# A change to a kernel

A Trainium2 kernel in raw Bass. Each change is traced through the code before it is run; then its result is given, and at the end why.

## The inputs

From the reference program:

~~~python
D_MODEL = 2048
BATCH = 1
SEQ = 256
DEPTH = 1
CHUNK = 64
EPS = 1e-6
GMLP_BLOCK = 128
GMLP_WIDTH = D_MODEL // 2
GMLP_GROUPS = 8
GMLP_GROUP_DIM = GMLP_WIDTH // GMLP_GROUPS
HEAD_DIM = 64
N_Q_HEADS = 16
N_KV_HEADS = 4
GQA_GROUP = N_Q_HEADS // N_KV_HEADS
WINDOW = 128
WINDOW_CHUNKS = WINDOW // CHUNK
Q_WIDTH = N_Q_HEADS * HEAD_DIM
KV_WIDTH = N_KV_HEADS * HEAD_DIM
N_BUCKETS = 32
MAX_DISTANCE = 128
D_FF = 4 * D_MODEL
CONV_WIDTH = 3
OFF_U = 0
OFF_V = OFF_U + GMLP_WIDTH
OFF_Q = OFF_V + GMLP_WIDTH
OFF_K = OFF_Q + Q_WIDTH
OFF_KV = OFF_K + KV_WIDTH
OFF_GA = OFF_KV + KV_WIDTH
OFF_GB = OFF_GA + D_MODEL
IN_COLS = OFF_GB + D_MODEL
kernel_name = "hybrid_gmlp_swa_sink_block"
_drawn_inputs = setup_inputs
def setup_inputs(seed: int = 0) -> dict:
    key = jax.random.key(seed)
    ks = jax.random.split(key, 20)
    f32 = jnp.float32
    nrm = lambda k, shp, sc: jax.random.normal(k, shp, f32) * sc
    return {
        "x": nrm(ks[0], (BATCH, SEQ, D_MODEL), 1.0),
        "ln_pre_mix": 1.0 + nrm(ks[1], (D_MODEL,), 0.05),
        "w_in": nrm(ks[2], (D_MODEL, IN_COLS), D_MODEL ** -0.5),
        "ln_v_g": 1.0 + nrm(ks[3], (GMLP_WIDTH,), 0.05),
        "ln_v_b": nrm(ks[4], (GMLP_WIDTH,), 0.02),
        "w_spatial": nrm(ks[5], (GMLP_GROUPS, GMLP_BLOCK, GMLP_BLOCK), GMLP_BLOCK ** -0.5),
        "b_spatial": 1.0 + nrm(ks[6], (GMLP_GROUPS, GMLP_BLOCK), 0.1),
        "rel_bias": nrm(ks[7], (N_BUCKETS, N_Q_HEADS), 0.2),
        "sinks": nrm(ks[8], (N_Q_HEADS,), 0.5),
        "w_a_out": nrm(ks[9], (GMLP_WIDTH, D_MODEL), GMLP_WIDTH ** -0.5),
        "w_b_out": nrm(ks[10], (Q_WIDTH, D_MODEL), Q_WIDTH ** -0.5),
        "w_o": nrm(ks[11], (D_MODEL, D_MODEL), D_MODEL ** -0.5),
        "ln_post_mix": 1.0 + nrm(ks[12], (D_MODEL,), 0.05),
        "ln_pre_ffn": 1.0 + nrm(ks[13], (D_MODEL,), 0.05),
        "w_up": nrm(ks[14], (D_MODEL, 2 * D_FF), D_MODEL ** -0.5),
        "conv_w": nrm(ks[15], (CONV_WIDTH, 2 * D_FF), CONV_WIDTH ** -0.5),
        "w_down": nrm(ks[16], (D_FF, D_MODEL), D_FF ** -0.5),
        "ln_post_ffn": 1.0 + nrm(ks[17], (D_MODEL,), 0.05),
    }
def setup_inputs(seed=0):
    import zlib
    import numpy as np
    out = dict(_drawn_inputs(seed))
    spreads = {}
    factors = {'ln_v_b': 5.617, 'sinks': 8.0}
    for name, (base, spread) in spreads.items():
        noise = np.random.default_rng([zlib.crc32(name.encode()), seed]).standard_normal(out[name].shape)
        drawn = base * np.exp(spread * noise) if base else spread * noise
        out[name] = __import__('jax').numpy.asarray(drawn.astype(out[name].dtype))
    for name, factor in factors.items():
        out[name] = (out[name] * factor).astype(out[name].dtype)
    return out
~~~

## The kernel

This version passes the check below. Parts that the changes do not touch are left out, as marked.

~~~python
import math
from contextlib import ExitStack
import concourse.bass as bass
from concourse import mybir
ALU = mybir.AluOpType
ACT = mybir.ActivationFunctionType
AX = mybir.AxisListType
F32 = mybir.dt.float32
F32R = mybir.dt.float32r
P = 128
S = 256
T = S // P
D = 2048
KD = D // P
# ... lines 15 to 24 left out
FF = 4 * D
# ... lines 26 to 28 left out
OFF_GA = OFF_Q + QW + 2 * KVW
REL = 192
UNIT = 2048
HALF = UNIT // 2
RAW = 4
# ... lines 34 to 39 stand in the diff
N_GATE = N_U + 2 * 2 * GW // GC
N_Y = N_GATE + 2 * 2 * 2 * D // GC
N_WO = N_Y + 2 * 2 * D // GC
N_UP = N_WO + 2 * KD
N_DOWN = N_UP + 2 * 2 * 2 * FF // GC
# ... lines 45 to 49 left out
G_UP = G_Y + 2 * D // GC
G_END = G_UP + 2 * FF // GC
XPIECES = ((0, 1), (1, 2), (2, 3), (3, 4), (4, 8), (8, 16))
def block_program(nc, x, x_t, pre_gains, w_in, ln_v_g, ln_v_b, w_spatial, b_spatial, rel_bias, sinks, w_a_out, w_b_out,
                  w_o, ln_post_mix, w_up, conv_w, w_down, ln_post_ffn, bucket_onehot, out):
# ... lines 55 to 60 stand in the diff
    with ExitStack() as ctx:
        def sb(name, shape, dt=F32):
            return ctx.enter_context(nc.sbuf_tensor(name, shape, dt))
        def sem(name):
            return ctx.enter_context(nc.semaphore(name))
        raw = sb("raw", [P, RAW, UNIT])
        w_hi = sb("w_hi", [P, RING, HALF], F32R)
        w_lo_padded = sb("w_lo", [P, RING, HALF + P], F32R)
        w_lo = w_lo_padded[:, :, 0:HALF]
        w_lo_shifted = [w_lo_padded[:, slot, 2:2 + HALF] for slot in range(RING)]
# ... lines 71 to 76 stand in the diff
        relb = sb("relb", [BUCKETS, HQ])
        onehot = sb("onehot", [BUCKETS, REL])
        sink_nat = sb("sink_nat", [P, HQ])
        sink = sb("sink", [P, HQ])
        rrow = sb("rrow", [P, S])
# ... lines 82 to 126 left out
        ffT = region(4096, FF // P, S)
# ... lines 128 to 130 left out
        cval = region(20480 + 1544, 2, S)
        gelu = region(20480 + 2056, 2, S)
        yn = [region(20480, T, SW), region(4096, T, SW)]
        forms = actT[:].rearrange("p k a s -> p (k a s)")
        B1, B2, BT, BLK = 0, 512, 1536, 512
# ... lines 136 to 143 stand in the diff
        wo_s123, wo_s4 = region(23168, 3 * P), region(23552, P)
        def given(unit):
            return unit.sweep.src[:, unit.k:unit.k + 2, :].rearrange("p k s -> p (k s)")[:, P:4 * P]
        def part_of_actT(k):
            return actT[:, k:k + 2, :, :].rearrange("p k a s -> p (k a s)")
# ... lines 149 to 152 left out
        raw_landed = [sem(f"raw_landed{i}") for i in range(RAW)]
# ... lines 154 to 160 left out
        small = {k: sem(f"{k}_landed") for k in ("relb", "onehot", "gains", "convw", "ws", "sink", "bsp",
# ... lines 162 to 166 left out
        hi_ready = sem("hi_ready")
        lo_ready = sem("lo_ready")
        half_used = sem("half_used")
        copied = sem("copied")
        summed = sem("summed")
# ... lines 172 to 219 left out
        ff_done = sem("ff_done")
        form_summed = sem("form_summed")
        form_hi = sem("form_hi")
        form_lo = sem("form_lo")
        v_staged = sem("v_staged")
        u_copied = sem("u_copied")
        u_summed = sem("u_summed")
        u_rounded = sem("u_rounded")
# ... lines 228 to 233 stand in the diff
        LAST_SQ, LAST_SUM = (22, 23), (24, 25)
        WARM, WARM_OUT = 28, 29
        ROOT, RECIP = 32, 64
        MAX, TOP, SHIFT, SINKEXP, SUM, DEN, RDEN = range(7)
# ... lines 238 to 241 left out
        SUMS, HALVES_HI = 7, 5
        class Sweep:
            def __init__(self, index, start, units, sevens, src, sums, s123, s4, p_bank, behind=None):
                self.index, self.start, self.units, self.sevens = index, start, units, sevens
                self.src, self.sums, self.s123, self.s4, self.p_bank = src, sums, s123, s4, p_bank
                self.place = behind.place + 2 * (behind.units - len(behind.sevens)) if behind else 0
                self.ring_start = behind.ring_start if behind else start
                self.middle = range(sevens[0], sevens[-1] + 1)
                self.left = range(sevens[-1] + 1, units)
                self.done = (behind.done if behind else []) + [start + 2 * u + j + 1 for u in range(units)
# ... lines 252 to 261 stand in the diff
                self.sweep = sweep
                self.k = 2 * u
                self.before = sweep.start + 2 * u
                self.slot = u % RAW
                self.landed = 16 * (self.before // 2 // RAW + 1)
                sevens = [x for x in sweep.sevens if x < u]
                self.forms = FORMS[sweep.index] + len(sevens)
                self.place = sweep.place + 2 * (u - len(sevens))
                self.freed = sweep.start + 2 * (sevens[-1] + 1 if sevens else 0)
                self.seven = u in sweep.sevens
                self.first = u == sweep.sevens[0]
                self.last = u == sweep.sevens[-1]
                self.early_sums = self.first or self.seven and u - 2 not in sweep.sevens
# ... lines 275 to 280 stand in the diff
            return i // REP * REP + i % 2 * 2 + i % REP // 2
        def att_base(kv, n):
            return kv * sum(ATT) + n * ATT[0]
        block = ctx.enter_context(nc.Block())
        @block.sync
        def _(sp):
            def load(m, slot, src):
                if not (isinstance(m, int) and m == 0):
                    sp.wait_ge(lo_ready, 8 * m + (2 * slot - 6))
                dst = raw[:, slot, :].rearrange("p (k c) -> p k c", k=src.shape[1])
                sp.dma_start(dst, src).then_inc(raw_landed[slot], 16)
            def load_x(i):
                k0, k1 = XPIECES[i]
                sp.dma_start(xT[:, k0:k1, :], x_t[:, k0:k1, :]).then_inc(x_landed[i], 16)
# ... lines 295 to 297 left out
            def units_b(m, w, i, c0):
                for s in range(RAW):
                    load(m, s, w[:, bass.ds(8 * i + 2 * s, 2), c0:c0 + SW])
# ... lines 301 to 315 left out
            for s in range(RAW):
                load(1, s, w_in[:, 8 + 2 * s:10 + 2 * s, OFF_V:OFF_V + SW])
                if s == 1:
                    sp.dma_start(xn, x.rearrange("(t p) d -> p t d", p=P)).then_inc(x_rows_landed, 16)
            sp.dma_start(relb[:], rel_bias).then_inc(small["relb"], 16)
            sp.dma_start(onehot[:], bucket_onehot).then_inc(small["onehot"], 16)
            sp.dma_start(sink_nat[:], sinks.partition_broadcast(P)).then_inc(small["sink"], 16)
            sp.dma_start(wsT, w_spatial).then_inc(small["ws"], 16)
            sp.dma_start(convw[:], conv_w).then_inc(small["convw"], 16)
            sp.dma_start(lnvg, ln_v_g.partition_broadcast(P)).then_inc(small["lnvg"], 16)
            sp.dma_start(lnvb, ln_v_b.partition_broadcast(P)).then_inc(small["lnvb"], 16)
            sp.dma_start(bsp, b_spatial.partition_broadcast(P)).then_inc(small["bsp"], 16)
# ... lines 328 to 331 left out
            with sp.Fori(0, D // (2 * GC)) as i:
                for s in range(RAW):
                    load(i + N_Y // 8, s, (w_a_out, w_b_out)[s % 2][:, :, bass.ds(i * (2 * GC) + s // 2 * GC, GC)])
            for sweep in range(2):
                for i in range(KD // 8):
                    units_b(N_WO // 8 + sweep * (KD // 8) + i, w_o, i, sweep * SW)
            for s in range(RAW):
# ... lines 339 to 349 stand in the diff
                sp.dma_start(out[t * P:(t + 1) * P, c0:c1], x1[:, t, c0:c1]).then_inc(out_stored, 16)
            sp.wait_ge(out_stored, 16 * len(pieces))
        @block.gpsimd
        def _(pool):
# ... lines 354 to 366 left out
        def _(act):
            def split(m, h, fresh=False, free=None):
                if fresh and h == 2:
                    act.wait_ge(third_half_landed, 16)
                else:
                    act.wait_ge(raw_landed[h // 2], 16 * m + 16)
# ... lines 373 to 398 left out
            def split_first_rows(which, before, t):
                tokens = slice(t * P, (t + 1) * P)
# ... lines 401 to 539 left out
            def y_turn(i, first=False):
                m = i + N_Y // 8
                g = 4 * i + G_Y
                for h in range(8):
# ... lines 544 to 561 left out
                    if h == (4 if first else 3):
                        if first:
                            act.wait_ge(scaled, G_Y)
                        for off in (0, KD):
                            part = gates[:, bass.ds(4 * i + off, 4), :]
# ... lines 567 to 574 left out
            def round_given(unit):
                block = raw[:, unit.slot, :]
                act.wait_ge(raw_landed[unit.slot], unit.landed)
                act.wait_ge(half_used, unit.freed)
                act.activation(b_hi[:, B2:BT], block[:, 2 * BLK:4 * BLK], ACT.Copy).then_inc(form_hi, 1)
                act.activation(b_hi[:, B1:B2], block[:, 0:BLK], ACT.Copy).then_inc(form_hi, 1)
                act.activation(a_hi, given(unit), ACT.Copy).then_inc(form_hi, 1)
            def round_sums(unit):
                n = SUMS * unit.forms
                sums = unit.sweep.sums
                act.wait_ge(form_summed, n + 2)
                act.activation(b_hi[:, BT:BT + 2 * BLK], sums[:, 0, :], ACT.Copy).then_inc(form_hi, 1)
                act.wait_ge(form_summed, n + 6)
                act.activation(s_hi[:, 0:3 * P], unit.sweep.s123, ACT.Copy)
                act.activation(s_hi[:, 3 * P:4 * P], unit.sweep.s4, ACT.Copy).then_inc(form_hi, 1)
                act.wait_ge(form_summed, n + 7)
                act.activation(b_hi[:, BT + 2 * BLK:BT + 4 * BLK], sums[:, 1, :], ACT.Copy).then_inc(hi_ready, 2)
            def b_half(unit, j):
                slot = (unit.place + j) % RING
                act.wait_ge(half_used, unit.free_at(j))
# ... lines 595 to 606 stand in the diff
            def copy_p1(sweep):
                act.wait_ge(half_used, sweep.sevens_done)
                act.activation(sweep.sums[:, 1, 0:BLK], ps[:, sweep.p_bank, :], ACT.Copy).then_inc(u_copied, 1)
            act.wait_ge(br_lo, 4)
            for t in range(T):
# ... lines 612 to 644 left out
            act.wait_ge(half_used, N_UP)
# ... lines 646 to 661 left out
            for t in range(T):
                root(FFN_IN, t, 3 * T)
            copy_out(G_UP, 0, N_UP + 7)
            def gelu_of(it):
                act.wait_ge(conv_step, 2 * CONV * it + CONV)
# ... lines 667 to 683 stand in the diff
                act.wait_ge(u_summed, 12)
# ... lines 685 to 690 stand in the diff
                    copy_out(G_END - 1, 2, N_DOWN)
                    gelu_of(FF // GC - 1)
            act.wait_ge(ff_done, FF // GC)
            act.dma_start(gain2, ln_post_ffn.partition_broadcast(P)).then_inc(small["gain2"], 16)
            middle(down0)
# ... lines 696 to 723 left out
        def _(dve):
            def split(m, h, shifted=True):
                dve.wait_ge(hi_ready, 8 * m + (h + 1))
                lo = w_lo_shifted[h % RING] if shifted else w_lo[:, h % RING, :]
# ... lines 728 to 767 left out
            def split_first_rows(which, before, t):
                tokens = slice(t * P, (t + 1) * P)
# ... lines 770 to 876 left out
            def gate_turn(kv, n, first=False):
# ... lines 878 to 880 left out
                at = att_base(kv, n)
# ... lines 882 to 897 left out
                at = at + 1
                if not first:
                    pv_copy(kv if n else kv - 1, 1 - n)
                if n == 0:
                    dve.wait_ge(att, at)
                    dve.tensor_tensor(sc, sc, mask0.unsqueeze(1).broadcast_to([P, REP, P]), ALU.add).then_inc(att, 1)
                    at = at + 1
# ... lines 905 to 938 left out
            def branch(g, bank, c, which, is_out=False):
                done = YS * c
# ... lines 941 to 984 left out
            def two(v):
                return v.rearrange("p (b c) -> p b c", b=2)
# ... lines 987 to 990 left out
            def sum_forms(unit, done):
                n = SUMS * unit.forms
                sweep = unit.sweep
                block = raw[:, unit.slot, :]
                quarters = block.rearrange("p (a b c) -> p a b c", a=2, b=2)
                t13, t2, t4 = two(sweep.sums[:, 0, :]), sweep.sums[:, 1, 0:BLK], sweep.sums[:, 1, BLK:2 * BLK]
                b21, b22 = block[:, 2 * BLK:3 * BLK], block[:, 3 * BLK:4 * BLK]
                a11, a21 = sweep.src[:, unit.k, P:S], sweep.src[:, unit.k, 0:P]
                a12, a22 = sweep.src[:, unit.k + 1, P:S], sweep.src[:, unit.k + 1, 0:P]
                s1, s2, s3 = (sweep.s123[:, q * P:(q + 1) * P] for q in range(3))
                dve.wait_ge(lo_ready, done)
                dve.wait_ge(raw_landed[unit.slot], unit.landed)
                dve.tensor_tensor(s1, a21, a22, ALU.add).then_inc(form_summed, 1)
                dve.tensor_tensor(t13, quarters[:, :, 1, :], quarters[:, 0, :, :], ALU.subtract).then_inc(form_summed, 1)
                dve.wait_ge(form_summed, n + 1)
                dve.tensor_tensor(s2, s1, a11, ALU.subtract).then_inc(form_summed, 1)
                dve.tensor_tensor(s3, a11, a21, ALU.subtract).then_inc(form_summed, 1)
                dve.wait_ge(form_summed, n + 2)
                dve.tensor_tensor(t2, b22, sweep.sums[:, 0, 0:BLK], ALU.subtract).then_inc(form_summed, 1)
                dve.wait_ge(form_summed, n + 3)
# ... lines 1011 to 1016 stand in the diff
                n = HALVES_HI * unit.forms
                dve.wait_ge(form_hi, n + 1)
                rest(b_lo[:, B2:BT], raw[:, unit.slot, 2 * BLK:4 * BLK], b_hi[:, B2:BT]).then_inc(form_lo, 1)
                dve.wait_ge(form_hi, n + 2)
                rest(b_lo[:, B1:B2], raw[:, unit.slot, 0:BLK], b_hi[:, B1:B2]).then_inc(form_lo, 1)
                dve.wait_ge(form_hi, n + 3)
                rest(a_lo, given(unit), a_hi).then_inc(form_lo, 1)
            def rest_of_sums(unit):
                n = HALVES_HI * unit.forms
                sweep = unit.sweep
                dve.wait_ge(form_hi, n + 4)
                rest(b_lo[:, BT:BT + 2 * BLK], sweep.sums[:, 0, :], b_hi[:, BT:BT + 2 * BLK]).then_inc(form_lo, 1)
                dve.wait_ge(form_hi, n + 5)
                rest(s_lo[:, 0:3 * P], sweep.s123, s_hi[:, 0:3 * P])
                rest(s_lo[:, 3 * P:4 * P], sweep.s4, s_hi[:, 3 * P:4 * P]).then_inc(form_lo, 1)
# ... lines 1032 to 1037 stand in the diff
                rest(xs[:, slot, 1, :], unit.sweep.src[:, unit.k + j, :], xs[:, slot, 0, :])
                rest(w_lo[:, slot, :], raw[:, unit.slot, j * HALF:(j + 1) * HALF], w_hi[:, slot, :]).then_inc(lo_ready, 1)
            def middle(sweep):
                for u in sweep.middle:
                    unit, after = Unit(sweep, u), Unit(sweep, u + 1)
                    if unit.seven:
                        if not unit.early_sums:
                            sum_forms(unit, unit.before)
                        rest_of_given(unit)
                        rest_of_sums(unit)
                    else:
                        if after.early_sums:
                            sum_forms(after, unit.before)
                        b_half(unit, 0)
                        b_half(unit, 1)
            def sum_products(sweep):
                u, n = sweep.sums, 4 * sweep.index
                p5, p6, p7 = (ps[:, sweep.p_bank + q, :] for q in (1, 2, 3))
                dve.wait_ge(u_copied, sweep.index + 1)
                dve.tensor_tensor(u[:, 1, BLK:SW], p6, u[:, 1, 0:BLK], ALU.add).then_inc(u_summed, 1)
                dve.wait_ge(u_summed, n + 1)
                dve.tensor_tensor(u[:, 0, 0:BLK], p7, u[:, 1, BLK:SW], ALU.add).then_inc(u_summed, 1)
# ... lines 1060 to 1062 left out
            def add_sums(sweep, used):
                dve.wait_ge(half_used, used)
                dve.wait_ge(u_summed, 4 * sweep.index + 4)
                for t in range(T):
                    part = two(sweep.sums[:, t, :])
# ... lines 1068 to 1095 left out
            def residual(piece, t, parts=1):
# ... lines 1097 to 1102 left out
                for c0 in range(piece * XC, (piece + 1) * XC, width):
                    part = x1[:, t, c0:c0 + width]
# ... lines 1105 to 1111 left out
            def first_columns_mean(sweep_col, i, sq_count, tot_count):
                dve.wait_ge(sq_done, sq_count)
                part = stat[:, LAST_SUM[i]:LAST_SUM[i] + 1]
# ... lines 1115 to 1162 left out
            def conv(g, local, it, src, dst, tile0):
                done = CONV * local
# ... lines 1165 to 1177 left out
            def gate_half(it, first=False):
                g = 2 * it + G_UP
                if not first:
                    dve.wait_ge(conv_step, 2 * CONV * it)
                add_out(g, 0, gsum[:, :, 2:])
                if not first:
                    dve.wait_ge(gelu_done, it)
                    conv(g, 2 * it, it, gsum, cgate, 0)
            def first_gate_conv():
                dve.wait_ge(small["convw"], 16)
                dve.wait_ge(rrow_tr, 2)
                dve.tensor_copy(rrow[:], ps[:, 4, 0:S]).then_inc(rrow_done, 1)
                dve.wait_ge(rrow_done, 2)
                conv(G_UP, 0, 0, gsum, cgate, 0)
            def value_half(it, first=False):
                g = 2 * it + (G_UP + 1)
                dve.wait_ge(conv_step, 2 * CONV * it + CONV)
                add_out(g, 2, vsum[:, :, 2:])
                if not first:
                    dve.wait_ge(ff_done, it)
                conv(g, 2 * it + 1, it, vsum, cval, FF // P)
            def product(it):
# ... lines 1200 to 1209 stand in the diff
                        value_half(it - 1, first=second)
                    if h == 7:
                        gate_half(it)
                        product(it - 1)
# ... lines 1214 to 1217 left out
            def rest_of_u():
                for t in range(T):
                    dve.wait_ge(u_rounded, t + 1)
                    dve.tensor_tensor(u_lo[:, t * SW:(t + 1) * SW], yn[1][:, t, :],
                                      u_hi[:, t * SW:(t + 1) * SW].bitcast(F32), ALU.subtract).then_inc(u_rest, 1)
# ... lines 1223 to 1250 stand in the diff
            for t in range(T):
                dve.wait_ge(sq_done, 5 * T + t + 2)
                dve.tensor_tensor(yn[0][:, t, :], yn[0][:, t, :], gain2[:, 0:SW], ALU.mult).then_inc(sw_out, 1)
            def result(t, sweep, outs, c0=0, c1=SW):
                dve.wait_ge(sw_out, outs)
                part = x1[:, t, sweep * SW + c0:sweep * SW + c1]
                dve.scalar_tensor_tensor(out=part, in0=yn[sweep][:, t, c0:c1],
                                         scalar=stat[:, RECIP + FFN_OUT + t:RECIP + FFN_OUT + t + 1], in1=part,
                                         op0=ALU.mult, op1=ALU.add).then_inc(fin, 1)
# ... lines 1260 to 1275 left out
        def _(pe):
# ... lines 1277 to 1282 left out
            def half_a(m, h, k0, bank, rows_before):
                early = h < EARLY
                hi, lo = (early_hi[h], early_lo[h]) if early else (w_hi[:, h % RING, :], w_lo[:, h % RING, :])
# ... lines 1286 to 1297 left out
            def wide_of_tile(m, h, t, columns, bank, rows_before):
                tokens = slice(t * P, (t + 1) * P)
# ... lines 1300 to 1317 left out
            def pair_a(m, h0, k0, k_first, k_last, bank, lo_first=False, branch_lo=False, wide_next=False):
# ... lines 1319 to 1330 left out
                def run_lo(signal):
                    for h in (h0, h0 + 1):
# ... lines 1333 to 1335 left out
                        for i in range(4):
                            k = k0 + (h - h0) * 4 + i
                            for c in range(2):
                                last = h == h0 + 1 and i * GC + c * P == HALF - P
# ... lines 1340 to 1350 left out
            def half_b(ready, slot, bank, first, last):
                x_hi, x_lo = xs[:, slot, 0, :], xs[:, slot, 1, :]
                pe.wait_ge(lo_ready, ready)
                for t in range(T):
                    tokens = slice(t * P, (t + 1) * P)
# ... lines 1356 to 1362 left out
            def last_halves(m, between=None, products=None):
                def tile(t, h, columns):
                    tokens = slice(t * P, (t + 1) * P)
                    slot = h % RING
# ... lines 1367 to 1384 left out
            def half_v(k):
                slot = k % RING
# ... lines 1387 to 1498 left out
            with pe.Fori(1, (N_WO - N_Y) // 8) as i:
                y_turn(i)
            def b_turn(m, bank, halves, first=False, last=False):
                for h in halves:
# ... lines 1503 to 1512 stand in the diff
                    for x_part, y_part in ((0, 0), (0, 1), (1, 0)):
                        for x, y, bank, alone in products:
                            ins = pe.matmul(ps[:, bank, :], x[x_part], y[y_part],
                                            start=(unit.first and alone and x_part + y_part == 0),
                                            stop=(unit.last and alone and x_part == 1))
                    return ins
                p1 = (a_given(0), b(B1), p_bank, True)
                p2 = (a_given(2), b(B2), c_bank + 2, False)
                p3 = (a_sum(3), b(B2 + BLK), c_bank + 3, False)
                p4 = (a_given(1), b(BT + 3 * BLK), c_bank, False)
# ... lines 1523 to 1539 stand in the diff
                        ordinary(unit, 0)
                        ordinary(unit, 1)
            for h in range(2 * WO_SEVENS[0]):
                ordinary(Unit(wo_sweep, h // 2), h % 2, first=h == 0)
            pe.wait_ge(summed, G_UP)
# ... lines 1545 to 1571 left out
            narrow_early(m, 0, (0, 1), 0).then_inc(half_used, 1)
# ... lines 1573 to 1575 left out
            narrow_early(m, 1, (1,), 2).then_inc(half_used, 1)
# ... lines 1577 to 1581 left out
            with pe.Fori(1, FF // GC) as it:
                group_turn(it + N_UP // 8, 2 * it + G_UP)
            def add_products():
                pe.wait_ge(u_rest, T)
                for part in (u_hi, u_lo):
# ... lines 1587 to 1604 stand in the diff
_OUTS = [((1, S, D), "float32")]
def bucket_onehot():
    import numpy as np
    rel = np.arange(REL) - (2 * CHUNK - 1)
    exact = BUCKETS // 4
# ... lines 1610 to 1637 left out
~~~

## The check

Each version is built for the chip and then run in the instruction-level simulator with its race detector on. The run must end, and the outputs must be finite and agree with the reference within bounds. A version can fail by a data race, a semaphore race, a deadlock, NaN or inf, wrong values, a read of memory that it has not written, or a refusal by the build. The simulator fills memory that was never written with NaN and refuses most reads of bytes that still belong to an earlier tile.

## Change 1, to the kernel above

~~~diff
--- before.py
+++ after.py
@@ -34,6 +34,7 @@
 RING = 4
 GC = 256
 SW = 1024
+STORED = FF // GC - 2
 N_VSG = 0
 N_QKV = N_VSG + KD
 N_U = N_QKV + 2 * 2 * (QW + 2 * KVW) // GC
@@ -55,6 +56,7 @@
     x = x.rearrange("b s d -> (b s) d")
     out = out.rearrange("b s d -> (b s) d")
     bias_rows = nc.dram_tensor("bias_rows", (CHUNK, HQ * REL), F32, kind="Internal").ap()
+    token_forms = nc.dram_tensor("token_forms", (STORED, P, 12 * P), F32, kind="Internal").ap()
     def by_ktile(w):
         return w.rearrange("(k p) c -> p k c", p=P)
     w_in, w_a_out, w_b_out, w_o, w_up, w_down = (by_ktile(w) for w in (w_in, w_a_out, w_b_out, w_o, w_up, w_down))
@@ -71,6 +73,8 @@
         actT = sb("actT", [P, KD, 2, S], F32R)
         xs = sb("xs", [P, RING, 2, S], F32R)
         a_parts = sb("a_parts", [P, 2, 3 * P], F32R)
+        token_sums = sb("token_sums", [P, 4, P])
+        s_parts = sb("s_parts", [P, 2, 3 * P + 8 * P], F32R)
         ident = sb("ident", [P, P])
         gvec = sb("gvec", [P, 2, KD])
         convw = sb("convw", [P, 3, 2 * FF // P])
@@ -136,8 +140,9 @@
         b_hi, b_lo = forms[:, 0:7 * BLK], forms[:, 7 * BLK:14 * BLK]
         s_hi, s_lo = forms[:, 7168:7680], forms[:, 7680:8192]
         a_hi, a_lo = a_parts[:, 0, :], a_parts[:, 1, :]
-        s123 = convw[:].rearrange("p i t -> p (i t)")
-        s4 = rrow[:, 0:P]
+        staged_forms = xs[:].rearrange("p r a s -> p (r a s)")
+        st_x_hi, st_x_lo = (staged_forms[:, i * 512:(i + 1) * 512].rearrange("p (k s) -> p k s", k=2) for i in (0, 1))
+        st_s_hi, st_s_lo = (staged_forms[:, i * 512:(i + 1) * 512].rearrange("p (q s) -> p q s", q=4) for i in (2, 3))
         u_hi, u_lo, ident_r = forms[:, 0:2048], forms[:, 2048:4096], forms[:, 4096:4096 + P]
         gain2 = region(22528, D)
         wo_sums = region(19840, T, SW)
@@ -228,6 +233,12 @@
         u_rest = sem("u_rest")
         c_summed = sem("c_summed")
         fin = sem("fin")
+        tokens_summed = sem("tokens_summed")
+        tokens_hi = sem("tokens_hi")
+        tokens_lo = sem("tokens_lo")
+        token_forms_stored = sem("token_forms_stored")
+        x_lo_landed = [sem(f"x_lo_landed{i}") for i in range(RING // 2)]
+        s_parts_landed = [sem(f"s_parts_landed{i}") for i in range(2)]
         MIX_IN, LNV, MIX_OUT, FFN_IN, FFN_OUT = 0, 2, 4, 6, 8
         SWEEP_MIX, SWEEP_FFN = 10, 14
         ZSUM, ZNEG = 18, 20
@@ -252,10 +263,10 @@
                                                                if u not in sevens for j in range(2)]
                 self.sevens_done = start + 2 * sevens[-1] + 2
         WO_SEVENS = (3, 5)
-        DOWN_SEVENS = [(4, 6, 9, 11, 14, 16, 19, 21, 24, 26, 29), (4, 6, 9, 11, 13, 16, 18, 21, 23, 26, 28)]
+        DOWN_SEVENS = [tuple(range(4, 30, 2))] * 2
         wo_sweep = Sweep(0, N_WO, KD // 2, WO_SEVENS, gates, wo_sums, wo_s123, wo_s4, 0)
-        down0 = Sweep(1, N_DOWN, FF // P // 2, DOWN_SEVENS[0], ffT, yn[0], s123, s4, 0)
-        down1 = Sweep(2, N_DOWN + FF // P, FF // P // 2, DOWN_SEVENS[1], ffT, yn[1], s123, s4, 4, behind=down0)
+        down0 = Sweep(1, N_DOWN, FF // P // 2, DOWN_SEVENS[0], ffT, yn[0], None, None, 0)
+        down1 = Sweep(2, N_DOWN + FF // P, FF // P // 2, DOWN_SEVENS[1], ffT, yn[1], None, None, 4, behind=down0)
         FORMS = (0, len(WO_SEVENS), len(WO_SEVENS) + len(DOWN_SEVENS[0]))
         class Unit:
             def __init__(self, sweep, u):
@@ -275,6 +286,20 @@
             def free_at(self, j):
                 place = self.place + j
                 return self.sweep.done[place - RING] if place >= RING else self.sweep.ring_start + place - RING + 1
+        WO_SUMS, WO_HALVES, DOWN_SUMS, DOWN_HI, DOWN_LO = SUMS * FORMS[1], HALVES_HI * FORMS[1], 3, 4, 3
+        class DownUnit(Unit):
+            def __init__(self, sweep, u):
+                super().__init__(sweep, u)
+                self.stored = RAW <= u < STORED
+                n = self.forms - FORMS[1]
+                self.summed, self.hi, self.lo = WO_SUMS + DOWN_SUMS * n, WO_HALVES + DOWN_HI * n, WO_HALVES + DOWN_LO * n
+                self.part, self.part_landed = n % 2, 16 * (n // 2 + 1)
+                used = [w.start + 2 * v + 2 for w in (down0, down1) for v in w.sevens]
+                self.part_free = used[n - 2]
+                self.pair = self.place % RING // 2
+                before = [Unit(w, v) for w in (down0, down1)[:sweep.index] for v in range(RAW, STORED)
+                          if v not in w.sevens and (w is not sweep or v < u)]
+                self.x_lo_at = 16 * (1 + sum(v.place % RING // 2 == self.pair for v in before))
         CONV = 6
         YS = 3
         def head_at(i):
@@ -339,11 +364,40 @@
                 sp.wait_ge(lo_ready, N_UP + 2 * s - 6)
                 both = w_up[:, 4 * s:4 * s + 4, :].rearrange("p k (g c) -> p g k c", g=2)[:, :, :, 0:GC]
                 sp.dma_start(raw[:, s, :].rearrange("p (g k c) -> p g k c", g=2, k=4), both).then_inc(raw_landed[s], 16)
-            with sp.Fori(1, FF // GC) as i:
+            def store_token_forms(u):
+                sp.wait_ge(tokens_lo, u + 1)
+                sp.dma_start(token_forms[bass.ds(u, 1), :, :].rearrange("o p c -> p (o c)"), staged_forms[:, 4 * P:16 * P].bitcast(F32))\
+                  .then_inc(token_forms_stored, 16)
+            for i in (1, 2):
                 units_a(i + N_UP // 8, w_up, i * GC, i * GC + FF)
-            for sweep in range(2):
-                with sp.Fori(0, FF // P // 8) as i:
-                    units_b(i + (N_DOWN // 8 + sweep * (FF // P // 8)), w_down, i, sweep * SW)
+            with sp.Fori(3, FF // GC) as i:
+                for s in range(RAW):
+                    if s == 3:
+                        store_token_forms(i - 3)
+                    load(i + N_UP // 8, s, w_up[:, s % 2 * 8:s % 2 * 8 + 8, bass.ds(i * GC + s // 2 * FF, GC)])
+            def load_token_forms(unit):
+                parts = token_forms[unit.k // 2, :, :]
+                if unit.seven:
+                    if unit.part_landed > 16:
+                        sp.wait_ge(half_used, unit.part_free)
+                    sp.dma_start(s_parts[:, unit.part, :].bitcast(F32), parts[:, P:12 * P]).then_inc(s_parts_landed[unit.part], 16)
+                else:
+                    sp.wait_ge(half_used, unit.free_at(1))
+                    sp.dma_start(xs[:, 2 * unit.pair:2 * unit.pair + 2, 1, :].bitcast(F32),
+                                 parts[:, 0:4 * P].rearrange("p (k s) -> p k s", k=2)).then_inc(x_lo_landed[unit.pair], 16)
+            for sweep in (down0, down1):
+                for u in range(sweep.units):
+                    unit = DownUnit(sweep, u)
+                    sp.wait_ge(lo_ready, unit.before - 6)
+                    sp.dma_start(raw[:, unit.slot, :].rearrange("p (k c) -> p k c", k=2),
+                                 w_down[:, unit.k:unit.k + 2, (sweep.index - 1) * SW:sweep.index * SW])\
+                      .then_inc(raw_landed[unit.slot], 16)
+                    if sweep is down0 and u == 2:
+                        store_token_forms(STORED - 1)
+                    if sweep is down0 and u == RAW:
+                        sp.wait_ge(token_forms_stored, 16 * STORED)
+                    if RAW <= u - 1 < STORED:
+                        load_token_forms(DownUnit(sweep, u - 1))
             pieces = [(0, 0, SW), (0, SW, D)] + [(1, c, c + SW // 2) for c in range(0, D, SW // 2)]
             for i, (t, c0, c1) in enumerate(pieces):
                 sp.wait_ge(fin, i + 1)
@@ -595,12 +649,21 @@
                 act.activation(xs[:, slot, 0, :], unit.sweep.src[:, unit.k + j, :], ACT.Copy)
                 act.wait_ge(raw_landed[unit.slot], unit.landed)
                 act.activation(w_hi[:, slot, :], raw[:, unit.slot, j * HALF:(j + 1) * HALF], ACT.Copy).then_inc(hi_ready, 1)
+            def round_block_sums(unit):
+                sums = unit.sweep.sums
+                act.wait_ge(form_summed, unit.summed + 1)
+                act.activation(b_hi[:, BT:BT + 2 * BLK], sums[:, 0, :], ACT.Copy).then_inc(form_hi, 1)
+                act.wait_ge(form_summed, unit.summed + 3)
+                act.activation(b_hi[:, BT + 2 * BLK:BT + 4 * BLK], sums[:, 1, :], ACT.Copy).then_inc(hi_ready, 2)
             def middle(sweep):
                 for u in sweep.middle:
                     unit = Unit(sweep, u)
                     if unit.seven:
                         round_given(unit)
-                        round_sums(unit)
+                        if sweep is wo_sweep:
+                            round_sums(unit)
+                        else:
+                            round_block_sums(DownUnit(sweep, u))
                     else:
                         b_half(unit, 0)
                         b_half(unit, 1)
@@ -667,17 +730,27 @@
                 if not (isinstance(it, int) and it == 0):
                     act.wait_ge(ff_done, it)
                 act.activation(gelu, cgate, ACT.Gelu_apprx_tanh).then_inc(gelu_done, 1)
-            def up_turn(it):
+            def round_tokens(it, first):
+                act.wait_ge(ff_done, it - 1)
+                if not first:
+                    act.wait_ge(token_forms_stored, 16 * it - 32)
+                act.activation(st_x_hi, ffT[:, bass.ds(2 * it - 4, 2), :], ACT.Copy).then_inc(tokens_hi, 1)
+                act.wait_ge(tokens_summed, 4 * it - 4)
+                act.activation(st_s_hi, token_sums[:], ACT.Copy).then_inc(tokens_hi, 1)
+            def up_turn(it, forms=True, first_forms=False):
                 m = it + N_UP // 8
                 for h in range(8):
                     split(m, h)
+                    if forms and h == 2:
+                        round_tokens(it, first_forms)
                     if h == 3:
                         copy_out(2 * it + (G_UP - 1), 2, 8 * m)
                         gelu_of(it - 1)
                     if h == 7:
                         copy_out(2 * it + G_UP, 0, 8 * m + 4)
-            up_turn(1)
-            with act.Fori(2, FF // GC) as it:
+            up_turn(1, forms=False)
+            up_turn(2, first_forms=True)
+            with act.Fori(3, FF // GC) as it:
                 up_turn(it)
             def round_u():
                 act.activation(ident_r, ident[:], ACT.Copy)
@@ -685,6 +758,7 @@
                 for t in range(T):
                     act.activation(u_hi[:, t * SW:(t + 1) * SW], yn[1][:, t, :], ACT.Copy).then_inc(u_rounded, 1)
             act.wait_ge(ff_done, 4)
+            act.wait_ge(token_forms_stored, 16 * STORED)
             for h in range(8):
                 b_half(Unit(down0, h // 2), h % 2)
                 if h == 3:
@@ -1011,6 +1085,20 @@
                 dve.tensor_tensor(sweep.s4, a12, s2, ALU.subtract).then_inc(form_summed, 1)
                 dve.wait_ge(form_summed, n + 5)
                 dve.tensor_tensor(t4, b21, t2, ALU.subtract).then_inc(form_summed, 1)
+            def sum_blocks(unit, done):
+                sums = unit.sweep.sums
+                block = raw[:, unit.slot, :]
+                quarters = block.rearrange("p (a b c) -> p a b c", a=2, b=2)
+                t2, t4 = sums[:, 1, 0:BLK], sums[:, 1, BLK:2 * BLK]
+                b21, b22 = block[:, 2 * BLK:3 * BLK], block[:, 3 * BLK:4 * BLK]
+                dve.wait_ge(lo_ready, done)
+                dve.wait_ge(raw_landed[unit.slot], unit.landed)
+                dve.tensor_tensor(two(sums[:, 0, :]), quarters[:, :, 1, :], quarters[:, 0, :, :], ALU.subtract)\
+                   .then_inc(form_summed, 1)
+                dve.wait_ge(form_summed, unit.summed + 1)
+                dve.tensor_tensor(t2, b22, sums[:, 0, 0:BLK], ALU.subtract).then_inc(form_summed, 1)
+                dve.wait_ge(form_summed, unit.summed + 2)
+                dve.tensor_tensor(t4, b21, t2, ALU.subtract).then_inc(form_summed, 1)
             def rest(lo, full, hi):
                 return dve.tensor_tensor(lo, full, hi.bitcast(F32), ALU.subtract)
             def rest_of_given(unit):
@@ -1032,6 +1120,33 @@
                 dve.wait_ge(hi_ready, unit.before + 2)
                 rest(b_lo[:, BT + 2 * BLK:BT + 4 * BLK], sweep.sums[:, 1, :], b_hi[:, BT + 2 * BLK:BT + 4 * BLK])\
                     .then_inc(lo_ready, 2)
+            def rest_of_given_blocks(unit):
+                dve.wait_ge(form_hi, unit.hi + 1)
+                rest(b_lo[:, B2:BT], raw[:, unit.slot, 2 * BLK:4 * BLK], b_hi[:, B2:BT]).then_inc(form_lo, 1)
+                dve.wait_ge(form_hi, unit.hi + 2)
+                rest(b_lo[:, B1:B2], raw[:, unit.slot, 0:BLK], b_hi[:, B1:B2]).then_inc(form_lo, 1)
+            def rest_of_block_sums(unit):
+                sums = unit.sweep.sums
+                dve.wait_ge(form_hi, unit.hi + 4)
+                rest(b_lo[:, BT:BT + 2 * BLK], sums[:, 0, :], b_hi[:, BT:BT + 2 * BLK]).then_inc(form_lo, 1)
+                dve.wait_ge(hi_ready, unit.before + 2)
+                rest(b_lo[:, BT + 2 * BLK:BT + 4 * BLK], sums[:, 1, :], b_hi[:, BT + 2 * BLK:BT + 4 * BLK])\
+                    .then_inc(lo_ready, 2)
+            def stored_unit(unit):
+                for j in range(2):
+                    slot = (unit.place + j) % RING
+                    dve.wait_ge(hi_ready, unit.before + j + 1)
+                    rest(w_lo[:, slot, :], raw[:, unit.slot, j * HALF:(j + 1) * HALF], w_hi[:, slot, :]).then_inc(lo_ready, 1)
+            def down_middle(sweep):
+                for u in sweep.middle:
+                    unit = DownUnit(sweep, u)
+                    if not unit.seven:
+                        stored_unit(unit)
+                    else:
+                        if not unit.first:
+                            sum_blocks(unit, unit.before)
+                        rest_of_given_blocks(unit)
+                        rest_of_block_sums(unit)
             def b_half(unit, j):
                 slot = (unit.place + j) % RING
                 dve.wait_ge(hi_ready, unit.before + j + 1)
@@ -1200,10 +1315,31 @@
                 dve.wait_ge(gelu_done, it + 1)
                 dve.wait_ge(conv_step, 2 * CONV * it + 2 * CONV)
                 dve.tensor_tensor(ffT[:, bass.ds(2 * it, 2), :], gelu, cval, ALU.mult).then_inc(ff_done, 1)
+            def sum_tokens(it):
+                at = 2 * it - 4
+                def tokens(k, t):
+                    return ffT[:, bass.ds(at + k, 1), t * P:(t + 1) * P]
+                s1, s2, s3, s4 = (token_sums[:, q:q + 1, :] for q in range(4))
+                a11, a21, a12, a22 = tokens(0, 1), tokens(0, 0), tokens(1, 1), tokens(1, 0)
+                dve.wait_ge(ff_done, it - 1)
+                dve.tensor_tensor(s1, a21, a22, ALU.add).then_inc(tokens_summed, 1)
+                dve.tensor_tensor(s3, a11, a21, ALU.subtract).then_inc(tokens_summed, 1)
+                dve.wait_ge(tokens_summed, 4 * it - 7)
+                dve.tensor_tensor(s2, s1, a11, ALU.subtract).then_inc(tokens_summed, 1)
+                dve.wait_ge(tokens_summed, 4 * it - 5)
+                dve.tensor_tensor(s4, a12, s2, ALU.subtract).then_inc(tokens_summed, 1)
+            def rest_of_tokens(it):
+                dve.wait_ge(tokens_hi, 2 * it - 2)
+                dve.tensor_tensor(st_x_lo, ffT[:, bass.ds(2 * it - 4, 2), :], st_x_hi.bitcast(F32), ALU.subtract)
+                dve.tensor_tensor(st_s_lo, token_sums[:], st_s_hi.bitcast(F32), ALU.subtract).then_inc(tokens_lo, 1)
             def up_turn(it, second=False):
                 m = it + N_UP // 8
                 for h in range(8):
                     split(m, h)
+                    if not second and h == 1:
+                        sum_tokens(it)
+                    if not second and h == 5:
+                        rest_of_tokens(it)
                     if second and h == 1:
                         first_gate_conv()
                     if h == 3:
@@ -1223,28 +1359,34 @@
             for h in range(8):
                 unit = Unit(down0, h // 2)
                 if h == 7:
-                    sum_forms(Unit(down0, RAW), unit.before + 1)
+                    sum_blocks(DownUnit(down0, RAW), unit.before + 1)
                 b_half(unit, h % 2)
                 if h == 3:
                     value_half(FF // GC - 1)
                     product(FF // GC - 1)
             dve.wait_ge(ff_done, FF // GC)
-            middle(down0)
+            down_middle(down0)
             for h in range(down0.left[0] * 2, FF // P):
                 if h == FF // P - 1:
                     sum_products(down0)
-                b_half(Unit(down0, h // 2), h % 2)
+                if h // 2 >= STORED:
+                    b_half(Unit(down0, h // 2), h % 2)
+                elif h % 2:
+                    stored_unit(DownUnit(down0, h // 2))
             for h in range(8):
                 unit = Unit(down1, h // 2)
                 b_half(unit, h % 2)
                 if h == 3:
                     add_sums(down0, N_DOWN + FF // P)
-            sum_forms(Unit(down1, RAW), unit.before + 2)
-            middle(down1)
+            sum_blocks(DownUnit(down1, RAW), unit.before + 2)
+            down_middle(down1)
             for h in range(down1.left[0] * 2, FF // P):
                 if h == FF // P - 2:
                     sum_products(down1)
-                b_half(Unit(down1, h // 2), h % 2)
+                if h // 2 >= STORED:
+                    b_half(Unit(down1, h // 2), h % 2)
+                elif h % 2:
+                    stored_unit(DownUnit(down1, h // 2))
                 if h == FF // P - 2:
                     rest_of_u()
             dve.wait_ge(small["gain2"], 16)
@@ -1503,10 +1645,15 @@
                     half_b(8 * m + (h + 1), h % RING, bank, first and h == 0, last and h == 7)
             def seven_products(unit):
                 p_bank, c_bank = unit.sweep.p_bank, 4 - unit.sweep.p_bank
+                down = unit.sweep is not wo_sweep
+                given_lo, sums_hi, sums_lo = a_lo, s_hi, s_lo
+                if down:
+                    parts = s_parts[:, unit.part, :]
+                    given_lo, sums_hi, sums_lo = parts[:, 0:3 * P], parts[:, 3 * P:7 * P], parts[:, 7 * P:11 * P]
                 def a_given(q):
-                    return a_hi[:, q * P:(q + 1) * P], a_lo[:, q * P:(q + 1) * P]
+                    return a_hi[:, q * P:(q + 1) * P], given_lo[:, q * P:(q + 1) * P]
                 def a_sum(q):
-                    return s_hi[:, q * P:(q + 1) * P], s_lo[:, q * P:(q + 1) * P]
+                    return sums_hi[:, q * P:(q + 1) * P], sums_lo[:, q * P:(q + 1) * P]
                 def b(at):
                     return b_hi[:, at:at + BLK], b_lo[:, at:at + BLK]
                 def together(products):
@@ -1523,17 +1670,22 @@
                 p5 = (a_sum(0), b(BT), p_bank + 1, True)
                 p6 = (a_sum(1), b(BT + 2 * BLK), p_bank + 2, True)
                 p7 = (a_sum(2), b(BT + BLK), p_bank + 3, True)
-                pe.wait_ge(form_lo, HALVES_HI * unit.forms + 3)
+                if down:
+                    pe.wait_ge(form_hi, unit.hi + 3)
+                    pe.wait_ge(s_parts_landed[unit.part], unit.part_landed)
+                pe.wait_ge(form_lo, unit.lo + 2 if down else HALVES_HI * unit.forms + 3)
                 together((p1, p2))
-                pe.wait_ge(form_lo, HALVES_HI * unit.forms + 5)
+                pe.wait_ge(form_lo, unit.lo + 3 if down else HALVES_HI * unit.forms + 5)
                 together((p3, p5, p7))
                 pe.wait_ge(lo_ready, unit.before + 2)
                 together((p4, p6)).then_inc(half_used, 2)
             def ordinary(unit, j, first=False, last=False):
+                if unit.sweep is not wo_sweep and unit.stored and j == 0:
+                    pe.wait_ge(x_lo_landed[unit.pair], unit.x_lo_at)
                 half_b(unit.before + j + 1, (unit.place + j) % RING, 4 - unit.sweep.p_bank, first, last)
             def middle(sweep):
                 for u in sweep.middle:
-                    unit = Unit(sweep, u)
+                    unit = Unit(sweep, u) if sweep is wo_sweep else DownUnit(sweep, u)
                     if unit.seven:
                         seven_products(unit)
                     else:
@@ -1587,18 +1739,18 @@
                     for bank in range(4):
                         pe.matmul(ps[:, bank, :], ident_r, part[:, bank * BLK:(bank + 1) * BLK], start=False, stop=False)
             for h in range(8):
-                ordinary(Unit(down0, h // 2), h % 2, first=h == 0)
+                ordinary(DownUnit(down0, h // 2), h % 2, first=h == 0)
             pe.wait_ge(summed, G_END)
             middle(down0)
             for h in range(down0.left[0] * 2, FF // P):
-                ordinary(Unit(down0, h // 2), h % 2, last=h == FF // P - 1)
+                ordinary(DownUnit(down0, h // 2), h % 2, last=h == FF // P - 1)
             pe.wait_ge(u_summed, 8)
             for h in range(8):
-                ordinary(Unit(down1, h // 2), h % 2, first=h == 0)
+                ordinary(DownUnit(down1, h // 2), h % 2, first=h == 0)
             pe.wait_ge(c_summed, 2 * T)
             middle(down1)
             for h in range(down1.left[0] * 2, FF // P - 4):
-                ordinary(Unit(down1, h // 2), h % 2)
+                ordinary(DownUnit(down1, h // 2), h % 2)
             last_halves(N_END // 8 - 1, products=add_products)
 _INS = ["x", "x_t", "pre_gains", "w_in", "ln_v_g", "ln_v_b", "w_spatial", "b_spatial", "rel_bias", "sinks", "w_a_out",
         "w_b_out", "w_o", "ln_post_mix", "w_up", "conv_w", "w_down", "ln_post_ffn"]
~~~

### Trace

1. Hunks in order.
- `STORED = FF // GC - 2` is 30.
- DRAM `token_forms` (30, 128, 1536).
- SBUF `token_sums` (2048 B per partition) and `s_parts` (11264 B).
- `s123`/`s4` over `convw`/`rrow` go; four staging views over `xs` come.
- Eight semaphores are added.
- Sevens become 4, 6, …, 28 in both down sweeps.
- `DownUnit` carries the new counts.
- SP stores forms during the up turns and reloads them in the down sweeps.
- ACT gains `round_tokens` and `round_block_sums`.
- DVE gains `sum_tokens`, `rest_of_tokens`, `sum_blocks`, `stored_unit` and `down_middle`.
- PE takes operands from `s_parts` and waits for the new landings.

2. Space. Printed tensors in bytes: raw 32768, w_hi 16384, w_lo 18432, actT 32768, xs 8192, a_parts 3072, new 13312, small ones 4160. If the regions are one tensor reaching `region(22528, D)`, that adds 98304, giving 227392. The physical 224 KiB is 229376, leaving at most 1984 for hidden tensors. The old printed sum is 214080, already above 208 KiB, so that bound was not in force under this reading. The regions' base and lines 82 to 126 are left out, so the total stays open.

3. Staging layout. `xs` flat is 4·2·256 = 2048 words: x_hi 0..511, x_lo 512..1023, s_hi 1024..1535, s_lo 1536..2047. The store takes `[4 * P:16 * P]`, so a DRAM row is x_lo (4P), s_hi (4P), s_lo (4P). A seven loads `parts[:, P:12 * P]`: x_lo[P:4P], then s_hi, then s_lo. PE slices 0:3P, 3P:7P and 7P:11P, which match. `a_hi` comes from `given`, also flat P:4P. The sums order s1..s4 matches `a_sum(0..3)`. An ordinary unit loads `parts[:, 0:4 * P]` as k=2 into two slots: right shape.

4. Up-turn counts. DVE sums at it=2 with base 4(it-2)=0: s1 gives 1, s3 gives 2, wait 4it-7=1; s2 gives 3, wait 4it-5=3; s4 gives 4. ACT waits 4it-4=4. At it=31 the base is 116 and ACT waits 120. `tokens_hi` rises by 2 a turn and DVE waits 2it-2. `tokens_lo` is it-1 after turn it, so store u=it-2 waits u+1. Stores 0..28 come from SP i=3..31 and 29 at down0 u==2: thirty in all. The DVE loop header is left out; `not second` gives the forms from it=2 if the loop starts there.

5. Is staging overwritten while being stored? At it=3 ACT waits `16 * it - 32` = 16, the end of store 0, before touching either hi half. DVE's lo writes follow `tokens_hi`. So only one store is in flight on `token_forms_stored`, and no partial counts mix. At it=2 the earlier readers of `xs` were the w_o products; `act.wait_ge(half_used, N_UP)` precedes. `token_sums` is rewritten only after DVE waited for ACT's read through `tokens_hi`. Ordered.

6. Can the up turns deadlock? SP at turn i loads slots 0, 1, 2 (lo_ready 8m-6, -4, -2), then store i-3 waits for `tokens_lo` i-2, raised by DVE at h==5 of turn i-1. Only slot 3 sits behind it. ACT at h==2 needs slots 0 and 1, ff_done it-1 (product(it-2), DVE turn it-1 h==7), and store it-3. All reach back to turn it-1 or to earlier work of this turn. No cycle.

7. Entry to down0. Could `b_half` write `xs` before store 29 ends? `act.wait_ge(token_forms_stored, 16 * STORED)` stands in front of the loop, and DVE follows `hi_ready`. SP issues store 29 after the u==2 weights, whose wait is N_DOWN-2, met by the last up turn. SP waits 480 itself before any reload, which closes the DRAM read.

8. Form counters. w_o leaves form_summed 14, form_hi 10, form_lo 10. A down seven raises them by 3, 4 and 3: three sums; three given roundings plus one block sum; two given rests plus one. At unit 4, PE waits form_hi 13 for `a_hi`, form_lo 12 for B1/B2, then 13 for BT, then lo_ready before+2. For down1 FORMS[2]=15, so n starts at 13: 53, 62, 49. These agree with 13 sevens.

9. Is anything in `sums` read too early or replaced too soon? `round_block_sums` waits +1 for row 0 and +3 for row 1, after t2 and t4. The next `sum_blocks` runs after DVE took `hi_ready` of the previous seven, so ACT is finished. For down1, `yn[1]` covers ffT k 0..7, and `unit.before + 2` puts `sum_blocks` after units 0..3 were copied; its later units start at k=8. Unit 4 is summed in advance in each sweep, and `if not unit.first` avoids repeating it.

10. Ring and reloads. Unit 5 has place 8, pair 0, and free_at(1) is done[5] = start+6, the end of unit 2, which last used pair 0. Unit 9 has place 12, done[9] = start+12, the end of unit 5. The next load into a pair therefore follows PE's use of the former, which itself waited for landing, so `x_lo_landed` cannot be filled by another DMA. `s_parts`: n=2 (unit 8) waits used[0] = start+10, the end of unit 4. For down1, down0 leaves place 2·(32-13)=38; `x_lo_at` counts the earlier loads of that pair across both sweeps. The last case is unit 29: stored, in `left`, `stored_unit` at h=59, and SP loads it at u=30.

11. Units 30 and 31 of down1 go through `last_halves`, with `slot = h % RING`, so unit 30 must have slot 0. Its place is 38+2·17=72, 72 % 4 = 0, and unit 31 has 74, slot 2. DVE computes their lo through `b_half` since h//2 ≥ 30. Agrees.

12. Does SP's order stall the down sweeps? At u=10 it waits lo_ready start+14 (unit 6), loads weights, then waits half_used start+12 (unit 5). Unit 5's x_lo was issued at u=6. A seven at unit 8 needs unit 4 finished. Every wait points back several units. `stored_unit` skips the xs rest but still raises lo_ready twice, so raw reuse by `before - 6` holds; ACT still writes xs hi and w_hi before `hi_ready`.

13. Legality. DMAs bitcast both ends to F32, so no HWDGE cast arises. DVE reads SBUF only, shapes [P,1,128] agree, partitions start at 0. The `o p c -> p (o c)` grouping has o of size 1; the Trainium skill does not say how that is built.

14. Weighing. No fault follows from printed lines. The riskiest new access is the x_lo DMA into `xs` beside PE's reads, closed by `sp.wait_ge(half_used, unit.free_at(1))` and `pe.wait_ge(x_lo_landed[unit.pair], unit.x_lo_at)`. Remaining doubt is space and builder rules for F32R data brought by DMA. The forecast is a pass.

Verdict before the run: it passes the check (chance of passing: 77 in 100).

### Result

The version passed the check. It also gave the right result on a Trainium2 chip.

## Why change 1 passed

A near version failed with a data race:

~~~text
RaceCondition: Single-core race (core 0)
WRITE(xs) without proper synchronization with prior op READ(xs) which is DVE instruction #1489, but this WRITE is only synchronized with DVE instructions through #1487.
Prior Instruction I-3657 : DVE TensorTensor wait:S[tokens_hi]>=R[DVE_tmp_3654] out=[dt.float32r@xs_set+512:[[2048, 128], [1, 512]]] in=[dt.float32@arena_set:R[DVE_tmp_3528][[24640, 128], [1, 512]], dt.float32@xs_set:[[2048, 128], [1, 512]]] op=AluOpType.subtract 
Current Instruction I-1745 : ACT Activation wait:S[half_used]>=437 out=[dt.float32r@xs_set:[[2048, 128], [1, 256]]] in=[dt.float32@arena_set+4096:[[24640, 128], [1, 256]], 0, 1, 0] func=ActivationFunctionType.Copy 
~~~

From that version to this one:

~~~diff
--- before.py
+++ after.py
@@ -759,4 +759,5 @@
                     act.activation(u_hi[:, t * SW:(t + 1) * SW], yn[1][:, t, :], ACT.Copy).then_inc(u_rounded, 1)
             act.wait_ge(ff_done, 4)
+            act.wait_ge(token_forms_stored, 16 * STORED)
             for h in range(8):
                 b_half(Unit(down0, h // 2), h % 2)
~~~

The easiest place to break is the handover of `xs` from form staging to the down ring. `st_x_hi` is words 0 to 511 of `xs`; the first `b_half` of down0 makes ACT write words 0 to 255.

DVE reads `st_x_hi` in `rest_of_tokens(it)` at h==5 of the last up turn. ACT's wait there, `half_used` at 437, proves that PE finished an earlier half and, as the message shows, reaches DVE only through #1487. The near version had no other wait covering this read. Its message names the pair: I-3657, the DVE subtraction reading `xs` at offset 0, and I-1745, the ACT copy writing there, ordered only through DVE #1487 while the read is #1489.

The one differing line, `act.wait_ge(token_forms_stored, 16 * STORED)`, orders them. The count 480 needs store 29, which SP issues after `sp.wait_ge(tokens_lo, u + 1)`, that is 30. DVE raises `tokens_lo` on the `st_s_lo` subtraction, behind the `st_x_lo` one. The same wait keeps ACT off the bytes store 29 still reads. The rule comes from the code and the message: a write needs a wait reaching another compute engine's last read. The Trainium skill supports the DMA part: the full increment marks completion. The near version on a chip is not run.

The trace in hindsight. The forecast was right. Step 7 decided it: it asked whether `b_half` could write `xs` before store 29 ends and quoted the line that the near version lacks. It named the store rather than DVE's own read of `st_x_hi`, the pair in the message; the same chain closes both.

Step 2's "that adds 98304" is too small: the message's arena stride is 24640 words, 98560 bytes, so the sum it formed becomes 227648 and leaves 1728, not 1984. The pass settles its doubt over space, and the doubts in steps 13 and 14 over the `o p c -> p (o c)` grouping and F32R data brought by DMA.

Step 2 rested on left-out region lines, and step 4 on the left-out DVE loop header. The counters of steps 8, 10 and 11 recount correctly. Step 13's "DMAs bitcast both ends to F32" is not exact: only the SBUF end is bitcast, while `token_forms` is declared F32; its conclusion that no cast arises holds.

To carry over. When a change borrows a buffer for staging and a later phase writes it again, check that the later phase's first writer waits on a count that follows the last staging read, by compute engine and by DMA. A wait on the later phase's own ring counter may not reach that read.
